# A change to a kernel

A Trainium2 kernel in Tile. Each change is traced through the code before it is run; then its result is given, and at the end why.

## The inputs

From the reference program:

~~~python
D_MODEL = 1024
BATCH = 1
SEQ = 512
DEPTH = 2
D_BRANCH = 512
M_HEADS = 4
M_HEAD_DIM = D_BRANCH // M_HEADS
M_CHUNK = 64
M_CONV = 4
R_BLOCKS = 8
R_BLOCK_DIM = D_BRANCH // R_BLOCKS
R_CONV = 4
R_C = 8.0
A_HEADS = 8
A_HEAD_DIM = D_BRANCH // A_HEADS
IDX_HEADS = 8
IDX_DIM = 64
TOPK_MAX = 256
Q_BLOCK = 128
ROPE_THETA = 10000.0
D_FF = 3 * D_MODEL
FFN_CONV = 3
EPS = 1e-6
IN_SPLITS = (
    2 * D_BRANCH,
    D_BRANCH,
    D_BRANCH,
    M_HEADS,
    M_HEADS,
    D_BRANCH,
    D_BRANCH,
    D_BRANCH,
    D_BRANCH,
    D_BRANCH,
    IDX_HEADS * IDX_DIM,
    IDX_DIM,
    IDX_HEADS,
    3 * D_MODEL,
)
N_IN = sum(IN_SPLITS)
kernel_name = 'hybrid_mlstm_rglru_dsa_trunk'
~~~

The reference program's inputs, by name, type and shape:

~~~text
x: float32 [1, 512, 1024]
positions: int32 [1, 512]
norm_mix: float32 [2, 1024]
w_in: float32 [2, 1024, 8272]
mlstm_conv_w: float32 [2, 4, 1024]
mlstm_conv_b: float32 [2, 1024]
mlstm_i_bias: float32 [2, 4]
mlstm_f_bias: float32 [2, 4]
mlstm_norm: float32 [2, 512]
rglru_conv_w: float32 [2, 4, 512]
rglru_conv_b: float32 [2, 512]
rglru_w_a: float32 [2, 8, 64, 64]
rglru_b_a: float32 [2, 512]
rglru_w_x: float32 [2, 8, 64, 64]
rglru_b_x: float32 [2, 512]
rglru_lambda: float32 [2, 512]
w_branch: float32 [2, 3, 512, 1024]
w_out: float32 [2, 1024, 1024]
norm_ffn: float32 [2, 1024]
ffn_up: float32 [2, 1024, 6144]
ffn_conv_w: float32 [2, 3, 3072]
ffn_conv_b: float32 [2, 3072]
ffn_down: float32 [2, 3072, 1024]
norm_final: float32 [1024]
~~~

## The kernel

This version passes the check below. Parts that the changes do not touch are left out, as marked.

~~~python
from contextlib import ExitStack, nullcontext
from types import SimpleNamespace
import numpy as np
import concourse.bass as bass
import concourse.tile as tile
from concourse import mybir
from concourse._compat import with_exitstack
F32 = mybir.dt.float32
FR = mybir.dt.float32r
BF = mybir.dt.bfloat16
I32 = mybir.dt.int32
AF = mybir.ActivationFunctionType
ALU = mybir.AluOpType
PSUM = bass.MemoryType.PSUM
P = 128
S = 512
D = 1024
NT = S // P
KD = D // P
DFF = 3072
NH = DFF // P
HC = 8
EPS = 1e-6
NEG = -1.0e30
GONE = -3.0e38
OFF = dict(qk=0, v=1024, o=1536, i=2048, f=2052, rx=2056, rg=2568, aq=3080, ak=3592, av=4104,
           qi=4616, ki=5128, w=5192, ga=5200, gb=6224, gc=7248)
C_MW, C_MB, C_RW, C_RB, C_BA, C_BX, C_LAM, C_FW, C_FB, C_IB, C_FBI, C_MN = 0, 32, 40, 56, 60, 64, 68, 72, 144, 168, 169, 170
NCH = 174
K_ID, K_MQ, K_MS, K_INV = 0, 128, 256, 384
NK = 385
SECTIONS = ("mv", "sm", "rx", "qk", "qi", "q", "k", "av", "mo")
@with_exitstack
def tile_trunk(ctx, tc, x, pos, wts, chan, rgw, const, norm_mix, norm_ffn, norm_final, out, depth=2, dbg=None):
    nc = tc.nc
    V, A, T, G = nc.vector, nc.scalar, nc.tensor, nc.gpsimd
    def pool(name, bufs, **kw):
        return ctx.enter_context(tc.tile_pool(name=name, bufs=bufs, **kw))
    one = pool("one", 1)
    wp = pool("wp", 3)
    rawp = pool("rawp", 2)
    slot = pool("slot", 1)
    m1p = pool("m1", 3)
    two = pool("two", 2)
    sml = pool("sml", 2)
    dram = pool("dram", 1, space=bass.MemoryType.DRAM)
    psA = pool("psA", 4, space=PSUM)
    psS = pool("psS", 2, space=PSUM)
    psT = pool("psT", 1, space=PSUM)
    psO = pool("psO", 1, space=PSUM)
    def accA():
        return psA.tile([P, 512], F32, tag="A", name="A")
    def accS():
        return psS.tile([P, 512], F32, tag="s", name="s")
    def accT():
        return psT.tile([P, 512], F32, tag="t", name="t")
    def accO():
        return psO.tile([P, 512], F32, tag="o", name="o")
    def S1(tag, shape=(P, 4, 512), dt=F32):
        return slot.tile(list(shape), dt, tag=tag, name=tag)
    def m1(dt=F32):
        return m1p.tile([P, 512], dt, tag="m1", name="m1")
    def tw(tag, shape=(P, 512), dt=F32):
        return two.tile(list(shape), dt, tag=tag, name=tag)
    xh = one.tile([P, KD, S], FR, name="xh")
    xl = one.tile([P, KD, S], FR, name="xl")
    kst = one.tile([P, NK], F32, name="kst")
    cosT = one.tile([P, S], F32, name="cosT")
    sinT = one.tile([P, S], F32, name="sinT")
    half = one.tile([P, 4], F32, name="half")
    res = {}
    def new_x():
        res["x"] = [S1(g, (P, 2, D)) for g in ("S11", "S12")]
    def X(t, cs=slice(0, D)):
        return res["x"][t // 2][:, t % 2, cs]
    new_x()
    nc.sync.dma_start(out=X(0), in_=x[0:P, :])
    ident = kst[:, K_ID:K_ID + P]
    V.memset(half, -0.5)
    warm = sml.tile([P, 1], F32, tag="rs", name="warm")
    A.activation(out=warm, in_=half[:, 0:1], func=AF.Square)
    wz = S1("S9", (P, 512), BF)
    V.memset(wz, 0.0)
    for _ in range(18):
        T.matmul(accS(), lhsT=wz[:, 0:P], rhs=wz, start=True, stop=True)
    nu = wts.shape[0]
    st = dict(dma=0, spl=0, use=0, slot=0)
    raws, spl, alt = {}, {}, {}
    def dma_to(n):
        while st["dma"] < min(n, nu):
            u = st["dma"]
            r = rawp.tile([P, 1024], F32, tag="raw", name="raw")
            nc.sync.dma_start(out=r, in_=wts[u])
            raws[u] = r
            st["dma"] += 1
    def split_to(n):
        while st["spl"] < min(n, nu):
            u = st["spl"]
            dma_to(u + 1)
            r = raws.pop(u)
            if u in alt:
                both = slot.tile([P, 2, 1024], FR, tag=alt.pop(u), name="wx")
                h, l = both[:, 0, :], both[:, 1, :]
            else:
                h = wp.tile([P, 1024], FR, tag="wh", name="wh")
                l = wp.tile([P, 1024], FR, tag="wl", name="wl")
            with tc.high_priority():
                A.activation(out=h, in_=r, func=AF.Copy)
                V.tensor_tensor(out=l, in0=r, in1=h.bitcast(F32), op=ALU.subtract)
            spl[u] = (h, l)
            st["spl"] += 1
    def unit(ahead=3):
        u = st["use"]
        st["use"] += 1
        split_to(u + ahead)
        dma_to(st["spl"] + 2)
        return spl.pop(u)
    def hl_split(ps, h, l):
        a = A.activation(out=h, in_=ps, func=AF.Copy)
        v = V.tensor_tensor(out=l, in0=ps, in1=h.bitcast(F32), op=ALU.subtract)
        return a, v
    def after(ins):
        return tc.issue_after(getattr(ins, "ins", ins))
    streams = []
    def pump():
        st["slot"] += 1
        for g in list(streams):
            if g[1]:
                with tc.high_priority():
                    r = next(g[0], None)
            else:
                r = next(g[0], None)
            if r is None:
                streams.remove(g)
    def run(g, high=True):
        streams.append((g, high))
    def drain():
        while streams:
            pump()
    def steps(fns, wait=0):
        for _ in range(wait):
            yield 1
        for f in fns:
            f()
            yield 1
    def f_mm(ps, w, b_h, b_l, nk):
        wh, wl = w
        n = 3 * nk
        i = 0
        for k in range(nk):
            for a, b in ((wl, b_h), (wh, b_l)):
                T.matmul(ps, lhsT=a[:, k, :], rhs=b[:, k, :], start=(i == 0), stop=False)
                i += 1
                if i == 12 and n > 12:
                    pump()
        for k in range(nk):
            i += 1
            T.matmul(ps, lhsT=wh[:, k, :], rhs=b_h[:, k, :], start=False, stop=(i == n))
        pump()
    def f_group():
        h, l = unit()
        ps = accA()
        f_mm(ps, (h.rearrange("p (k c) -> p k c", c=P), l.rearrange("p (k c) -> p k c", c=P)), xh, xl, KD)
        return ps
    def f_halves(mid):
        ws = [[w.rearrange("p (k c) -> p k c", c=P) for w in unit()] for _ in range(2)]
        ps = [accA(), accA()]
        for n in range(2):
            ts = slice(n * 256, (n + 1) * 256)
            for i, (w, p) in enumerate(zip(ws, ps)):
                f_mm(p[:, ts], w, xh[:, :, ts], xl[:, :, ts], KD)
                if n == 0:
                    mid[i]()
        return ps
    def t_block(ps, a_h, a_l, ws, t, start, stop):
        i, n, tt = 0, 6 * len(ws), slice(t * P, (t + 1) * P)
        for k0, h, l in ws:
            for j in range(2):
                for a, b in ((a_h, l), (a_l, h), (a_h, h)):
                    i += 1
                    T.matmul(ps, lhsT=a[k0 + j][:, tt], rhs=b[:, j, :], start=(start and i == 1), stop=(stop and i == n))
                    if i == 12 and n > 12:
                        pump()
    def t_units(k0, n, ahead):
        ws = []
        for u in range(n):
            h, l = unit(ahead)
            ws.append((k0 + 2 * u, h.rearrange("p (k c) -> p k c", c=512), l.rearrange("p (k c) -> p k c", c=512)))
        return ws
    def t_section(a_h, a_l, evac, hook=None, spare=()):
        ps = []
        alt.update({st["use"] + 5 + i: tag for i, tag in enumerate(spare)})
        for half_ in range(2):
            ws = t_units(4 * half_, 2, 3)
            for t in range(NT):
                if half_ == 0:
                    ps.append(accA())
                t_block(ps[t], a_h, a_l, ws, t, half_ == 0, half_ == 1)
                if half_ == 1:
                    evac(t, ps[t])
                elif hook and t in hook:
                    hook[t]()
                pump()
                if half_ and spare and t < 2:
                    split_to(st["use"] + 3 + t)
                    dma_to(st["spl"] + 2)
    def t_whole(a_h, a_l, evac, hook=None):
        ws = t_units(0, 4, 1)
        turned = {}
        for t in range(NT):
            ps = accA()
            with after(turned[t - 2]) if t - 2 in turned else nullcontext():
                t_block(ps, a_h, a_l, ws, t, True, True)
            a, v = evac(t, ps)
            if hook:
                turned[t] = hook(t)
            pump()
            with after(a), after(v):
                split_to(st["use"] + t if 0 < t < 3 else 0)
    XH = [xh[:, k, :] for k in range(KD)]
    XL = [xl[:, k, :] for k in range(KD)]
    class Norm:
        def __init__(self, row, tags, first=False):
            self.tags, self.xn, self.first = tags, {}, first
            self.g = slot.tile([P, D], F32, tag="S8", name="grow")
            (nc.sync if first else nc.scalar).dma_start(out=self.g, in_=row.partition_broadcast(P))
        def rows(self, t, sink=None):
            with tc.high_priority():
                xn = slot.tile([P, D], F32, tag=self.tags[t % len(self.tags)], name="xn")
                ss = sml.tile([P, 2], F32, tag="ss", name="ss")
                rs = sml.tile([P, 1], F32, tag="rs", name="rs")
                lo, hi = slice(0, 512), slice(512, D)
                if self.first and t == 0:
                    V.tensor_tensor_reduce(out=xn[:, lo], in0=X(t, lo), in1=X(t, lo), scale=1.0, scalar=0.0,
                                           op0=ALU.mult, op1=ALU.add, accum_out=ss[:, 0:1])
                else:
                    A.activation(out=xn[:, hi], in_=X(t, lo), func=AF.Square, accum_out=ss[:, 0:1])
                V.tensor_tensor(out=xn[:, lo], in0=X(t, lo), in1=self.g[:, lo], op=ALU.mult)
# ... lines 239 to 241 left out
                G.tensor_tensor(out=rs, in0=rs, in1=half[:, 0:1], op=ALU.pow)
                a = A.activation(out=xn[:, lo], in_=xn[:, lo], func=AF.Copy, scale=rs)
                v = V.scalar_tensor_tensor(out=xn[:, hi], in0=X(t, hi), scalar=rs, in1=self.g[:, hi],
                                       op0=ALU.mult, op1=ALU.mult)
                if sink:
                    for cs in (lo, hi):
                        sink(t, cs, xn[:, cs])
            self.xn[t] = xn
            return a, v
        def turn(self, t):
            def f():
                xn = self.xn.pop(t)
                with tc.high_priority():
                    for n in range(2):
                        ps = accS()
                        for c in range(4):
                            k = 4 * n + c
                            ins = T.transpose(ps[:, c * P:(c + 1) * P], xn[:, k * P:(k + 1) * P], ident)
                        self.last = hl_split(ps.rearrange("p (c t) -> p c t", c=4), xh[:, 4 * n:4 * n + 4, t * P:(t + 1) * P],
                                             xl[:, 4 * n:4 * n + 4, t * P:(t + 1) * P])
                return ins
            return f
    def to_F(src, t, H, L):
        ps = accT()
        for c in range(4):
            T.transpose(ps[:, c * P:(c + 1) * P], src[:, c * P:(c + 1) * P], ident)
        p3 = ps.rearrange("p (c t) -> p c t", c=4)
        hl_split(p3, H[:, :, t * P:(t + 1) * P], L[:, :, t * P:(t + 1) * P])
    def rope_tables():
        pi_ = m1(I32)
        nc.scalar.dma_start(out=pi_, in_=pos.partition_broadcast(P))
        ang = tw("th")
        V.tensor_copy(out=ang, in_=pi_)
        V.tensor_scalar(out=ang, in0=ang, scalar1=kst[:, K_INV:K_INV + 1], scalar2=None, op0=ALU.mult)
        tau = 2.0 * np.pi
        parts, rest = [], tau
        for bits in (8, 8, 8):
            e = np.floor(np.log2(rest)) - (bits - 1)
            v = float(np.floor(rest / 2.0 ** e) * 2.0 ** e)
            parts.append(v)
            rest -= v
        parts.append(float(np.float32(rest)))
        magic = 1.5 * 2.0 ** 23
        for sc in (4096.0, 1.0):
            n = tw("g1")
            V.tensor_scalar(out=n, in0=ang, scalar1=float(np.float32(1.0 / (tau * sc))), scalar2=magic,
                            op0=ALU.mult, op1=ALU.add)
            V.tensor_scalar(out=n, in0=n, scalar1=-magic, scalar2=None, op0=ALU.add)
            for v in parts:
                V.scalar_tensor_tensor(out=ang, in0=n, scalar=-v * sc, in1=ang, op0=ALU.mult, op1=ALU.add)
        lim = 3.1415925
        V.tensor_scalar(out=ang, in0=ang, scalar1=lim, scalar2=-lim, op0=ALU.min, op1=ALU.max)
        A.activation(out=sinT, in_=ang, func=AF.Sin)
        V.scalar_tensor_tensor(out=ang, in0=ang, scalar=-1.0, in1=ang, op0=ALU.mult, op1=ALU.min)
        V.tensor_scalar(out=ang, in0=ang, scalar1=float(np.float32(np.pi / 2)), scalar2=None, op0=ALU.add)
        A.activation(out=cosT, in_=ang, func=AF.Sin)
        res["cs"] = dram.tile([2, P, S], F32, name="cs")
        for n, tab in enumerate((cosT, sinT)):
            G.dma_start(out=res["cs"][n], in_=tab)
    def conv(ps, ch, cw, cb, ntap, step):
        acc = m1()
        with tc.high_priority():
            A.activation(out=acc, in_=ps, func=AF.Identity, scale=ch[:, cw + (ntap - 1) * step:cw + (ntap - 1) * step + 1],
                         bias=ch[:, cb:cb + 1])
            for d in range(1, ntap):
                j = ntap - 1 - d
                V.scalar_tensor_tensor(out=acc[:, d:], in0=ps[:, :S - d], scalar=ch[:, cw + j * step:cw + j * step + 1],
                                       in1=acc[:, d:], op0=ALU.mult, op1=ALU.add)
        return acc
    def softplus(sp, lam):
        u, w_, q1 = sp[:, 0, :], sp[:, 1, :], sp[:, 2, :]
        V.scalar_tensor_tensor(out=u, in0=lam, scalar=-1.0, in1=lam, op0=ALU.mult, op1=ALU.max)
        A.activation(out=u, in_=u, func=AF.Exp, scale=-1.0)
        V.tensor_scalar(out=w_, in0=u, scalar1=1.0, scalar2=None, op0=ALU.add)
        V.scalar_tensor_tensor(out=u, in0=w_, scalar=-1.0, in1=u, op0=ALU.add, op1=ALU.subtract)
        V.reciprocal(out=q1, in_=w_)
        V.tensor_tensor(out=u, in0=u, in1=q1, op=ALU.mult)
        A.activation(out=w_, in_=w_, func=AF.Ln)
        V.tensor_tensor(out=w_, in0=w_, in1=u, op=ALU.subtract)
    def rope_pair(place):
        for g in range(2):
            pa = f_group()
            pb = f_group()
            dh, dl = [dram.tile([2, 32, 4, S], F32, tag=n, name=n, bufs=2) for n in ("dh", "dl")]
            for half_, (u, v, op) in enumerate(((pa, pb, ALU.subtract), (pb, pa, ALU.add))):
                a, b = m1(), tw("th", dt=FR)
                b32 = b.bitcast(F32)
                with tc.high_priority():
                    V.tensor_tensor(out=a, in0=u, in1=cosT, op=ALU.mult)
                    V.tensor_tensor(out=b32, in0=v, in1=sinT, op=ALU.mult)
# ... lines 332 to 339 left out
    for l in range(depth):
# ... lines 341 to 354 left out
        ch = two.tile([P, NCH], F32, tag="ch", name="ch")
        nc.scalar.dma_start(out=ch, in_=chan[l])
        e = SimpleNamespace()
        F_ = slice(96, 100)
        R_ = slice(64, 68)
        def sec_mv():
            e.mv = S1("S3", (P, NT, 4, 129))
            V.memset(e.mv[:, :, :, 128:129], 1.0)
            def ev(t, ps):
                with tc.high_priority():
                    A.activation(out=e.mv[:, t, :, 0:128], in_=ps.rearrange("p (h d) -> p h d", h=4), func=AF.Copy)
            t_section(XH, XL, ev, mv_post)
        def sec_sm():
# ... lines 368 to 371 left out
            e.ki = one.tile([P, 2, S], FR, tag="ki", name="ki")
            cs = S1("S10", (P, 3, S))
            kf = cs[:, 2, :]
            smF = one.tile([P, S], F32, tag="wk", name="smF")
# ... lines 376 to 381 left out
            def k_turn():
                a, b = m1(), m1()
                for o0, o1, op in ((0, 32, ALU.subtract), (32, 0, ALU.add)):
                    V.tensor_tensor(out=a[o0:o0 + 32], in0=kf[o0:o0 + 32], in1=cs[o0:o0 + 32, 0, :], op=ALU.mult)
                    V.tensor_tensor(out=b[o0:o0 + 32], in0=kf[o1:o1 + 32], in1=cs[o1:o1 + 32, 1, :], op=ALU.mult)
                    V.tensor_tensor(out=a[o0:o0 + 32], in0=a[o0:o0 + 32], in1=b[o0:o0 + 32], op=op)
                hl_split(a[0:64], e.ki[0:64, 0, :], e.ki[0:64, 1, :])
                G.dma_start(out=e.ki[64:128].bitcast(F32), in_=e.ki[0:64].bitcast(F32))
# ... lines 390 to 417 left out
            e.gd = dram.tile([4, S], F32, name="gd")
# ... lines 419 to 421 left out
            def w_turn():
                pw = accT()
                for t in range(NT):
                    T.transpose(pw[:, 32 * t:32 * t + 32], smF[64:96, t * P:(t + 1) * P], kst[64:96, K_ID + 64:K_ID + 96])
                e.wT = one.tile([P, NT, 8], F32, tag="wT", name="wT")
                V.tensor_scalar(out=e.wT, in0=pw[:, 0:128].rearrange("p (t c) -> p t c", c=32)[:, :, 4:12],
                                scalar1=float(np.float32(8.0 ** -0.5)), scalar2=0.125, op0=ALU.mult, op1=ALU.mult)
            def b_turn():
                pw = accT()
                for j in range(10):
                    T.transpose(pw[:, 4 * j:4 * j + 4], e.Br[R_, j * P:(j + 1) * P], kst[R_, K_ID + 64:K_ID + 68])
                for j in range(4):
                    T.transpose(pw[:, 40 + 4 * j:44 + 4 * j], mm[R_, j * P:(j + 1) * P], kst[R_, K_ID + 64:K_ID + 68])
                e.BT = one.tile([P, 14, 4], F32, tag="BT", name="BT")
                V.tensor_copy(out=e.BT, in_=pw[:, 0:56].rearrange("p (b h) -> p b h", h=4))
            run(steps([w_turn, b_turn, k_turn], 8))
        def sec_qi():
            e.qi = [S1("S4", dt=FR), S1("S5", dt=FR)]
            def place(g, dh, dl):
                t = e.qi[g]
                return (t[0:64], dh), (t[64:128], dl)
            rope_pair(place)
        def sec_q():
            e.q = [S1("S7", dt=FR), S1("S11", dt=FR)]
            def place_q(g, dh, dl):
                t = e.q[g]
                return (t[0:64], dh), (t[64:128], dl)
            def place_k(g, dh, dl):
                if not e.k:
                    while not e.mixed:
                        pump()
                    e.k = [S1("S12", dt=FR), S1("S1", dt=FR)]
                    e.kl = [S1("S2", dt=FR), S1("S10", dt=FR)]
                return [(t[r], d) for t, d in ((e.k[g], dh), (e.kl[g], dl)) for r in (slice(0, 64), slice(64, 128))]
            rope_pair(place_q)
            rope_pair(place_k)
        def sec_av():
            e.av = S1("S6")
            def ev(t, ps):
                with tc.high_priority():
                    A.activation(out=e.av[:, t, :], in_=ps, func=AF.Copy)
            t_section(XH, XL, ev)
        def sec_mo():
            e.yaH, e.yaL = S1("S4", dt=FR), S1("S5", dt=FR)
            mn = sml.tile([P, 4], F32, tag="mn", name="mn")
# ... lines 467 to 482 left out
        def g_scores():
            for t in (1, 2, 3):
                W = (t + 1) * P
# ... lines 486 to 505 left out
        def g_topk():
            for _ in range(3):
# ... lines 508 to 510 left out
                W = (t + 1) * P
                wk = one.tile([P, S], F32, tag="wk", name="wk")
                src = sc
                for i in range(16):
                    m8 = sml.tile([P, 8], F32, tag="m8", name="m8")
# ... lines 516 to 524 left out
                bt = one.tile([P, W], BF, tag=f"bias{t}", name="bias")
# ... lines 526 to 530 left out
        def sec_qk():
            e.qkF = [S1("S1"), S1("S2")]
            for c in range(8):
                ps = f_group()
                acc = conv(ps, ch, C_MW + c, C_MB + c, 4, 8)
                th = tw("th")
                A.activation(out=th, in_=acc, func=AF.Tanh, scale=0.5)
                V.scalar_tensor_tensor(out=e.qkF[c // 4][:, c % 4, :], in0=th, scalar=1.0, in1=acc, op0=ALU.add,
                                       op1=ALU.mult)
        def g_mlstm():
# ... lines 541 to 543 left out
            def num(h, tb, SD):
                po = accO()
                for sb in range(tb + 1):
                    T.matmul(po[:, 0:129], lhsT=SD[:, sb * P:(sb + 1) * P], rhs=e.mv[:, sb, h, :],
                             start=(sb == 0), stop=(sb == tb))
                dd = sml.tile([P, 1], F32, tag="dd", name="dd")
                V.tensor_scalar(out=dd, in0=po[:, 128:129], scalar1=e.BT[:, 10 + tb, h:h + 1], scalar2=None, op0=ALU.max)
                V.scalar_tensor_tensor(out=dd, in0=po[:, 128:129], scalar=-1.0, in1=dd, op0=ALU.mult, op1=ALU.max)
                rc = sml.tile([P, 1], F32, tag="rc", name="rc")
                V.reciprocal(out=rc, in_=dd)
                A.activation(out=e.hn[:, tb, h * P:(h + 1) * P], in_=po[:, 0:128], func=AF.Identity, scale=rc)
            def spread(h):
                mb = tw("g3")
                G.dma_start(out=mb, in_=e.gd[h:h + 1, :].partition_broadcast(P))
                return mb
# ... lines 559 to 561 left out
            for h in range(4):
                mb = nxt
                for tb in range(NT):
# ... lines 565 to 567 left out
                    W = (tb + 1) * P
                    Dt = tw("D")
                    dm = two.tile([P, P], F32, tag="dmb", name="dmb")
# ... lines 571 to 581 left out
                    SD = tw("g2")
# ... lines 583 to 590 left out
            for tb in range(4):
                bs = sml.tile([P, 4, 6], F32, tag="bs", name="bs")
                ba = sml.tile([P, 4, 2], F32, tag="ba", name="ba")
# ... lines 594 to 596 left out
                rs = sml.tile([P, 4], F32, tag="rs4", name="rs4")
                V.tensor_scalar(out=rs, in0=ba[:, :, 1], scalar1=EPS, scalar2=None, op0=ALU.add)
                rp = sml.tile([P, 4], F32, tag="rp4", name="rp4")
# ... lines 600 to 604 left out
        def g_attn():
# ... lines 606 to 610 left out
            while todo or stage1 or stage2:
                if stage2:
# ... lines 613 to 619 left out
                    if hs[-1] == 7:
                        rc = sml.tile([P, 8], F32, tag="rca", name="rca")
# ... lines 622 to 634 left out
                if todo and (todo[0][0] == 0 or st["slot"] >= e.done.get(todo[0][0], 1 << 30) + 1):
                    t, hs = todo.pop(0)
                    if hs[0] == 0:
                        sums[t] = sml.tile([P, 8], F32, tag="sums", name="sums", bufs=3)
                    W, N = (t + 1) * P, max((t + 1) * P, 256)
                    ps, lg, pt = accS(), tw("g1"), tw("g2")
                    mx = sml.tile([P, 2], F32, tag="mx", name="mx")
                    for i, h in enumerate(hs):
                        q = e.q[h // 4][:, h % 4, t * P:(t + 1) * P]
                        T.matmul(ps[:, i * N:(i + 1) * N], lhsT=q, rhs=e.k[h // 4][:, h % 4, :N], start=True, stop=False)
                        T.matmul(ps[:, i * N:(i + 1) * N], lhsT=q, rhs=e.kl[h // 4][:, h % 4, :N], start=False, stop=True)
                    for i in range(len(hs)):
                        V.tensor_tensor_reduce(out=lg[:, i * N:i * N + W], in0=ps[:, i * N:i * N + W], in1=e.bias[t],
                                               scale=-0.125, scalar=3.0e38, op0=ALU.add, op1=ALU.min,
                                               accum_out=mx[:, i:i + 1])
                    for i, h in enumerate(hs):
                        A.activation(out=pt[:, i * N:i * N + W], in_=lg[:, i * N:i * N + W], func=AF.Exp, scale=-1.0,
                                     bias=mx[:, i:i + 1], accum_out=sums[t][:, h:h + 1])
                    stage1.append((t, hs, [pt[:, i * N:] for i in range(len(hs))]))
                yield 1
            e.ycH, e.ycL = S1("S6", dt=FR), S1("S7", dt=FR)
            for t in range(NT):
                to_F(e.yc[:, t, :], t, e.ycH, e.ycL)
                yield 1
        def g_rg(accs, R, U, H):
            hr = S1("S10")
            for c in range(4):
                while c not in accs:
                    yield 1
                pg = accS()
                T.matmul(pg, lhsT=e.rw[:, c, :], rhs=accs[c], start=True, stop=True)
                A.activation(out=R[:, c, :], in_=pg, func=AF.Identity, bias=ch[:, C_BA + c:C_BA + c + 1])
                yield 1
                pg = accS()
                T.matmul(pg, lhsT=e.rw[:, 4 + c, :], rhs=accs[c], start=True, stop=True)
                A.activation(out=U[:, c, :], in_=pg, func=AF.Tanh, scale=0.5, bias=e.bx[:, c:c + 1])
                V.scalar_tensor_tensor(out=U[:, c, :], in0=U[:, c, :], scalar=1.0, in1=accs[c], op0=ALU.add, op1=ALU.mult)
                yield 1
            A.activation(out=R, in_=R, func=AF.Sigmoid)
            yield 1
            for c in range(4):
                A.activation(out=H[:, c, :], in_=R[:, c, :], func=AF.Tanh, scale=e.sp8[:, 0, c:c + 1])
                A.activation(out=R[:, c, :], in_=R[:, c, :], func=AF.Exp, scale=e.sp8[:, 1, c:c + 1])
                sq = tw("sc")
                A.activation(out=sq, in_=R[:, c, :], func=AF.Square)
                V.scalar_tensor_tensor(out=H[:, c, :], in0=sq, scalar=1.0, in1=H[:, c, :], op0=ALU.add, op1=ALU.mult)
# ... lines 681 to 690 left out
        def sec_rx():
            sp = sml.tile([P, 3, 4], F32, tag="sp", name="sp")
            lam = ch[:, C_LAM:C_LAM + 4]
            with after(nrm.last[0]):
                softplus(sp, lam)
            w_ = sp[:, 1, :]
            e.sp8 = sml.tile([P, 2, 4], F32, tag="sp8", name="sp8")
            V.tensor_scalar(out=e.sp8[:, 0, :], in0=lam, scalar1=-1.0, scalar2=0.0, op0=ALU.mult, op1=ALU.max)
            V.tensor_tensor(out=e.sp8[:, 0, :], in0=e.sp8[:, 0, :], in1=w_, op=ALU.add)
            V.tensor_scalar(out=e.sp8[:, 0, :], in0=e.sp8[:, 0, :], scalar1=8.0, scalar2=None, op0=ALU.mult)
            V.tensor_scalar(out=e.sp8[:, 1, :], in0=e.sp8[:, 0, :], scalar1=-1.0, scalar2=None, op0=ALU.mult)
            e.bx = sml.tile([P, 4], F32, tag="bx", name="bx")
            V.tensor_scalar(out=e.bx, in0=ch[:, C_BX:C_BX + 4], scalar1=0.5, scalar2=None, op0=ALU.mult)
            e.rw = S1("S7", (P, 8, P))
            nc.scalar.dma_start(out=e.rw, in_=rgw[l].rearrange("p (a c) -> p a c", c=P))
            e.hr = dram.tile([P, 4, S], F32, name="hr")
            accs = {}
            run(g_rg(accs, S1("S4"), S1("S5"), S1("S6")), False)
            for c in range(4):
                accs[c] = conv(f_group(), ch, C_RW + c, C_RB + c, 4, 4)
        def branch(n, YH, YL):
            ths = {}
            def gate(j):
                pg = f_group()
                th = tw("th")
                with tc.high_priority():
                    A.activation(out=th, in_=pg, func=AF.Tanh, scale=0.5)
                ths[j] = th
            gate(0)
            for j in range(8):
                if j % 2 == 0:
                    ws = [w.rearrange("p (j k c) -> p j k c", j=2, c=P) for w in unit()]
                if j < 7:
                    gate(j + 1)
                pp = accA()
                f_mm(pp, [w[:, j % 2] for w in ws], YH, YL, 4)
                dst = e.mer[j // 4][:, j % 4, :]
                with tc.high_priority():
                    if n == 0:
                        V.scalar_tensor_tensor(out=dst, in0=ths[j], scalar=1.0, in1=pp, op0=ALU.add, op1=ALU.mult)
                    else:
                        tp = m1()
                        V.scalar_tensor_tensor(out=tp, in0=ths[j], scalar=1.0, in1=pp, op0=ALU.add, op1=ALU.mult)
                        V.tensor_tensor(out=dst, in0=dst, in1=tp, op=ALU.add)
                    if n == 2:
                        A.activation(out=MH[j], in_=dst, func=AF.Copy, scale=0.5)
                        V.scalar_tensor_tensor(out=ML[j], in0=dst, scalar=0.5, in1=MH[j].bitcast(F32),
                                               op0=ALU.mult, op1=ALU.subtract)
        e.todo, e.bias, e.k, e.mixed, e.gated = [], {}, None, False, False
        sec_mv()
        sec_sm()
# ... lines 742 to 745 left out
        run(g_scores())
        run(g_topk(), False)
        sec_q()
        sec_av()
        e.gated = sec_mo()
        run(g_attn())
        e.mer = [S1("S3"), S1("S8")]
        branch(0, e.yaH, e.yaL)
        ybH, ybL = S1("S4", dt=FR), S1("S5", dt=FR)
        ge = [tw(n) for n in ("D", "D", "sc", "sc")]
        for c in range(4):
            ps = f_group()
            with tc.high_priority():
                last = A.activation(out=ge[c], in_=ps, func=AF.Copy)
        with tc.high_priority():
            with after(last):
                for c in range(4):
                    A.activation(out=ge[c], in_=ge[c], func=AF.Gelu_apprx_tanh)
            for c in range(4):
                hr = m1()
                G.dma_start(out=hr, in_=e.hr[:, c, :])
                V.tensor_tensor(out=ge[c], in0=ge[c], in1=hr, op=ALU.mult)
                hl_split(ge[c], ybH[:, c, :], ybL[:, c, :])
        branch(1, ybH, ybL)
        if dbg:
            print("streams left", len(streams), st["slot"])
        drain()
        new_x()
        for i in range(2):
            G.dma_start(out=res["x"][i], in_=res["src"][2 * i * P:(2 * i + 2) * P, :].rearrange("(t p) d -> p t d", p=P))
        mhl = [S1(g, dt=FR) for g in ("S4", "S5", "S1", "S2")]
        MH = [mhl[j // 4][:, j % 4, :] for j in range(8)]
        ML = [mhl[2 + j // 4][:, j % 4, :] for j in range(8)]
        branch(2, e.ycH, e.ycL)
        def add_x(n, then=None):
            def ev(t, ps):
                d = X(t, slice(n * 512, (n + 1) * 512))
                with tc.high_priority():
                    V.tensor_tensor(out=d, in0=d, in1=ps, op=ALU.add)
                return then(t) if then else None
            return ev
        nrm = Norm(norm_ffn[l:l + 1, :], ("S9", "S6"))
        t_section(MH, ML, add_x(0), spare=("S7", "S10", "S3"))
        t_whole(MH, ML, add_x(1, nrm.rows), lambda t: nrm.turn(t)())
        ffn_mid = (lambda: 0, lambda: 0)
        tags = (("S4", "S6", "S5", "S9"), ("S1", "S2", "S3", "S7"))
        nch = NH // HC
        for cidx in range(nch):
            tg = tags[cidx % 2]
            hh = [S1(tg[0], dt=FR), S1(tg[1], dt=FR)]
            hl = [S1(tg[2], dt=FR), S1(tg[3], dt=FR)]
            for i in range(HC):
                m = cidx * HC + i
                if m == 0:
                    pg, pu = f_halves(ffn_mid)
                else:
                    pg = f_group()
                acc = conv(pg, ch, C_FW + m, C_FB + m, 3, 24)
                ge = tw("th")
                A.activation(out=ge, in_=acc, func=AF.Gelu_apprx_tanh)
                if m:
                    pu = f_group()
                hd = m1()
                with tc.high_priority():
                    V.tensor_tensor(out=hd, in0=ge, in1=pu, op=ALU.mult)
                hl_split(hd, hh[i // 4][:, i % 4, :], hl[i // 4][:, i % 4, :])
            HH = [hh[i // 4][:, i % 4, :] for i in range(HC)]
            HL = [hl[i // 4][:, i % 4, :] for i in range(HC)]
            end, last = cidx == nch - 1, l == depth - 1
            if end:
                nrm = Norm(norm_final[0:1, :] if last else norm_mix[l + 1:l + 2, :], ("S1", "S2"))
            t_section(HH, HL, add_x(0), spare=("S3", "S7", "S10") if end else ())
            if not end:
                t_section(HH, HL, add_x(1))
            elif not last:
                res["src"] = dram.tile([S, D], F32, name="xs")
                def keep(t):
                    G.dma_start(out=res["src"][t * P:(t + 1) * P, :], in_=X(t))
                    return nrm.rows(t)
                t_whole(HH, HL, add_x(1, keep), lambda t: nrm.turn(t)())
                mv_post = {}
            else:
                def sink(t, cs, xn):
                    nc.sync.dma_start(out=out[t * P:(t + 1) * P, cs], in_=xn)
                t_whole(HH, HL, add_x(1, lambda t: nrm.rows(t, sink)))
def _pack(w_in, w_branch, w_out, ffn_up, ffn_down, depth):
    units = []
    def f_unit(w, cols):
        k = w.shape[0] // P
        return w[:, cols].reshape(k, P, len(cols)).transpose(1, 0, 2).reshape(P, -1)
    def t_units(w, cols):
        for k0 in range(0, w.shape[0], 256):
            units.append(w[k0:k0 + 256, cols].reshape(2, P, 512).transpose(1, 0, 2).reshape(P, 1024))
    for l in range(depth):
        w = w_in[l]
        def r(o, n):
            return np.arange(o, o + n)
        def f_sec(name, n):
            for c in range(n // P):
                units.append(f_unit(w, r(OFF[name] + c * P, P)))
        def rope_sec(name):
            for g in range(2):
                for e in range(2):
                    cols = np.stack([r(OFF[name] + h * 64 + e * 32, 32) for h in range(4 * g, 4 * g + 4)], 1).ravel()
                    units.append(f_unit(w, cols))
        def branch(b, g):
            units.append(f_unit(w, r(OFF[g], P)))
            for j in range(8):
                if j % 2 == 0:
                    wb = w_branch[l, b][:, j * P:(j + 2) * P].reshape(4, P, 2, P).transpose(1, 2, 0, 3)
                    units.append(wb.reshape(P, 1024))
                if j < 7:
                    units.append(f_unit(w, r(OFF[g] + (j + 1) * P, P)))
        sm = np.zeros((D, P), w.dtype)
        sm[:, 0:64] = w[:, OFF["ki"]:OFF["ki"] + 64]
        sm[:, 64:68] = w[:, OFF["i"]:OFF["i"] + 4]
        sm[:, 68:76] = w[:, OFF["w"]:OFF["w"] + 8]
        sm[:, 96:100] = w[:, OFF["f"]:OFF["f"] + 4]
        secs = dict(mv=lambda: t_units(w, r(OFF["v"], 512)), sm=lambda: units.append(f_unit(sm, r(0, P))),
                    qk=lambda: f_sec("qk", 1024), qi=lambda: rope_sec("qi"),
                    q=lambda: rope_sec("aq"), k=lambda: rope_sec("ak"), av=lambda: t_units(w, r(OFF["av"], 512)),
                    mo=lambda: f_sec("o", 512), rx=lambda: f_sec("rx", 512))
        for name in SECTIONS:
            secs[name]()
        branch(0, "ga")
        f_sec("rg", 512)
        branch(1, "gb")
        branch(2, "gc")
        for n in range(2):
            t_units(w_out[l], r(n * 512, 512))
        for c in range(NH // HC):
            for i in range(HC):
                m = c * HC + i
                units.append(f_unit(ffn_up[l], r(m * P, P)))
                units.append(f_unit(ffn_up[l], r(DFF + m * P, P)))
            for n in range(2):
                t_units(ffn_down[l][c * HC * P:(c + 1) * HC * P], r(n * 512, 512))
    return np.ascontiguousarray(np.stack(units))
def _chan(a, depth):
    ch = np.zeros((depth, P, NCH), np.float32)
    def put(c0, v, n):
        ch[:, :, c0:c0 + n] = v.reshape(depth, n, P).transpose(0, 2, 1)
    put(C_MW, a["mlstm_conv_w"], 32)
    put(C_MB, a["mlstm_conv_b"], 8)
    put(C_RW, a["rglru_conv_w"], 16)
    put(C_RB, a["rglru_conv_b"], 4)
    put(C_BA, a["rglru_b_a"], 4)
    put(C_BX, a["rglru_b_x"], 4)
    put(C_LAM, a["rglru_lambda"], 4)
    put(C_FW, a["ffn_conv_w"], 72)
    put(C_FB, a["ffn_conv_b"], 24)
    put(C_MN, a["mlstm_norm"], 4)
    ch[:, 64:68, C_IB] = a["mlstm_i_bias"]
    ch[:, 96:100, C_FBI] = a["mlstm_f_bias"]
    return ch
def _rgw(a, depth):
    w = np.zeros((depth, P, 8, P), np.float32)
    for n, k in enumerate(("rglru_w_a", "rglru_w_x")):
        for b in range(8):
            r0 = 64 * (b % 2)
            w[:, r0:r0 + 64, 4 * n + b // 2, r0:r0 + 64] = a[k][:, b]
    return w.reshape(depth, P, 8 * P)
def _const():
    k = np.zeros((P, NK), np.float32)
    i = np.arange(P)
    k[:, K_ID:K_ID + P] = np.eye(P)
    k[:, K_MQ:K_MQ + P] = np.where(i[None, :] > i[:, None], NEG, 0.0)
    k[:, K_MS:K_MS + P] = np.where(i[None, :] < i[:, None], NEG, 0.0)
    inv = np.float32(10000.0) ** (-np.arange(0, 64, 2, dtype=np.float32) / np.float32(64))
    k[:, K_INV] = inv[i // 4]
    return k
def prepare(inputs, depth):
    a = {k: np.asarray(v) for k, v in inputs.items()}
    return {
        "x": np.ascontiguousarray(a["x"][0]),
        "pos": np.ascontiguousarray(a["positions"]),
        "wts": _pack(a["w_in"], a["w_branch"], a["w_out"], a["ffn_up"], a["ffn_down"], depth),
        "chan": _chan(a, depth),
        "rgw": _rgw(a, depth),
        "const": _const(),
        "norm_mix": np.ascontiguousarray(a["norm_mix"]),
        "norm_ffn": np.ascontiguousarray(a["norm_ffn"]),
        "norm_final": np.ascontiguousarray(a["norm_final"][None, :]),
    }
def kernel(**inputs):
    import concourse.bacc as _bacc
    from concourse.bass_utils import run_bass_kernel_spmd as _run
    depth = 2
    arrays = prepare(inputs, depth)
    nc = _bacc.Bacc("TRN2", target_bir_lowering=False, num_devices=1)
    feeds, args = {}, []
    for name, arr in arrays.items():
        feeds[f"in_{name}_dram"] = arr
        args.append(nc.dram_tensor(f"in_{name}_dram", arr.shape, mybir.dt.from_np(arr.dtype), kind="ExternalInput").ap())
    out = nc.dram_tensor("out_0_dram", (S, D), F32, kind="ExternalOutput").ap()
    with tile.TileContext(nc, schedule_with_timeline_sim=True) as tc:
        tile_trunk(tc, *args, out)
    r = _run(nc, [feeds], core_ids=[0])
    return r.results[0]["out_0_dram"].reshape(1, S, D)
~~~

## The check

Each version is built for the chip and then run in the instruction-level simulator with its race detector on. The run must end, and the outputs must be finite and agree with the reference within bounds. A version can fail by a data race, a semaphore race, a deadlock, NaN or inf, wrong values, a read of memory that it has not written, or a refusal by the build. The simulator fills memory that was never written with NaN and refuses most reads of bytes that still belong to an earlier tile. Tile gives a tile its slot at its first write; tiles of one tag take their slots in the order in which the code first writes them, while other ready work may be reordered; a deadlock over slots is found when the kernel is built. The race detector takes semaphore waits and drains, with what follows from them, as order. Queue order serves between TensorE's matmuls and transposes, except in the row-tile case below; on another engine it does not order a compute instruction's write after an earlier compute instruction's read, whatever the distance. It also counts as data races, when nothing orders them, two engines on one PSUM bank and 32-partition quadrant, reads included; two matmuls from different row tiles of one tiling mode into one bank and quadrant; and two Pool instructions in which different Q7 cores both read or both write the same 16 partitions, the cores being counted from each operand's start partition. A wait on an engine's compute instruction covers its earlier compute instructions. Most reads of SBUF or PSUM bytes last written under another tensor's name are refused, padding included.

## Change 1, to the kernel above

~~~diff
--- before.py
+++ after.py
@@ -29,6 +29,7 @@
 NCH = 174
 K_ID, K_MQ, K_MS, K_INV = 0, 128, 256, 384
 NK = 385
+QUADS = {(0, 4), (1, 0), (1, 4), (2, 0), (2, 4)}
 SECTIONS = ("mv", "sm", "rx", "qk", "qi", "q", "k", "av", "mo")
 @with_exitstack
 def tile_trunk(ctx, tc, x, pos, wts, chan, rgw, const, norm_mix, norm_ffn, norm_final, out, depth=2, dbg=None):
@@ -83,31 +84,64 @@
     V.memset(wz, 0.0)
     for _ in range(18):
         T.matmul(accS(), lhsT=wz[:, 0:P], rhs=wz, start=True, stop=True)
-    nu = wts.shape[0]
+    per = wts.shape[0] // depth
+    plan = []
+    for l in range(depth):
+        u = l * per
+        ffn = u + per - (NH // HC) * 3 * HC
+        plan += [(u + i, None) for i in range(ffn - u)]
+        u = ffn
+        for c in range(NH // HC):
+            for g in range(HC // 2):
+                if (c, 2 * g) in QUADS:
+                    nxt = [(u + 4 + i, None) for i in range(4)]
+                    plan += [(u, o) for o in "abcde"] + nxt[:1] + [(u, o) for o in "fg"] + nxt[1:]
+                elif (c, 2 * g - 2) not in QUADS:
+                    plan += [(u + i, None) for i in range(4)]
+                u += 4
+            plan += [(u + i, None) for i in range(HC)]
+            u += HC
+    nu = len(plan)
     st = dict(dma=0, spl=0, use=0, slot=0)
-    raws, spl, alt = {}, {}, {}
+    raws, spl, alt, quad = {}, {}, {}, {}
     def dma_to(n):
         while st["dma"] < min(n, nu):
-            u = st["dma"]
-            r = rawp.tile([P, 1024], F32, tag="raw", name="raw")
-            nc.sync.dma_start(out=r, in_=wts[u])
-            raws[u] = r
+            i = st["dma"]
+            u, op = plan[i]
+            if op is None:
+                r = rawp.tile([P, 1024], F32, tag="raw", name="raw")
+                nc.sync.dma_start(out=r, in_=wts[u])
+                raws[i] = r
+            elif op in "abcd":
+                k = "abcd".index(op)
+                if k % 2 == 0:
+                    quad[u, k], quad[u, k + 1] = (lambda t: (t[:, 0, :], t[:, 1, :]))(
+                        slot.tile([P, 2, 1024], F32, tag=("S8", "S10")[k // 2], name="quad"))
+                nc.sync.dma_start(out=quad[u, k], in_=wts[u + k])
             st["dma"] += 1
     def split_to(n):
         while st["spl"] < min(n, nu):
-            u = st["spl"]
-            dma_to(u + 1)
-            r = raws.pop(u)
-            if u in alt:
-                both = slot.tile([P, 2, 1024], FR, tag=alt.pop(u), name="wx")
+            i = st["spl"]
+            dma_to(i + 1)
+            u, op = plan[i]
+            if op is None:
+                r, add = raws.pop(i), None
+            else:
+                r, add = {"a": (0, None), "b": (0, 1), "c": (1, 2), "d": (3, None), "e": (0, 2), "f": (2, None),
+                          "g": (0, 3)}[op]
+                r, add = quad[u, r], None if add is None else quad[u, add]
+            if i in alt:
+                both = slot.tile([P, 2, 1024], FR, tag=alt.pop(i), name="wx")
                 h, l = both[:, 0, :], both[:, 1, :]
             else:
                 h = wp.tile([P, 1024], FR, tag="wh", name="wh")
                 l = wp.tile([P, 1024], FR, tag="wl", name="wl")
             with tc.high_priority():
+                if add is not None:
+                    V.tensor_tensor(out=r, in0=r, in1=add, op=ALU.add)
                 A.activation(out=h, in_=r, func=AF.Copy)
                 V.tensor_tensor(out=l, in0=r, in1=h.bitcast(F32), op=ALU.subtract)
-            spl[u] = (h, l)
+            spl[i] = (h, l)
             st["spl"] += 1
     def unit(ahead=3):
         u = st["use"]
@@ -172,6 +206,16 @@
                 if n == 0:
                     mid[i]()
         return ps
+    def q_mm(ps, x, start=True):
+        h, l = [w.rearrange("p (k c) -> p k c", c=2 * P) for w in unit()]
+        for j in range(2):
+            i = 0
+            for k in range(4):
+                for a, b in ((l, 0), (h, 1), (h, 0)):
+                    i += 1
+                    T.matmul(ps[:, j * 256:(j + 1) * 256], lhsT=a[:, k, j * P:(j + 1) * P], rhs=x[b][:, k, :],
+                             start=start and j == 0 and i == 1, stop=j == 1 and i == 12,
+                             skip_group_check=True)
     def t_block(ps, a_h, a_l, ws, t, start, stop):
         i, n, tt = 0, 6 * len(ws), slice(t * P, (t + 1) * P)
         for k0, h, l in ws:
@@ -788,27 +832,82 @@
         t_section(MH, ML, add_x(0), spare=("S7", "S10", "S3"))
         t_whole(MH, ML, add_x(1, nrm.rows), lambda t: nrm.turn(t)())
         ffn_mid = (lambda: 0, lambda: 0)
-        tags = (("S4", "S6", "S5", "S9"), ("S1", "S2", "S3", "S7"))
+        q4 = lambda a, n: a[:, 4 * (n % 2):4 * (n % 2) + 4, 256 * (n // 2):256 * (n // 2) + 256]
+        xq = {n: (q4(xh, n), q4(xl, n)) for n in range(4)}
+        def x_sums():
+            qa, qb = [S1(g, (P, 2, 4, 256)) for g in ("S8", "S10")]
+            a = [qa[:, 0], qa[:, 1], qb[:, 0], qb[:, 1]]
+            for n in (2, 3, 0, 1):
+                V.tensor_tensor(out=a[n], in0=xq[n][0].bitcast(F32), in1=xq[n][1].bitcast(F32), op=ALU.add)
+            for key, g, d, i0, i1, op in (("b", "S1", 3, 2, 3, ALU.subtract), ("c", "S2", 2, 0, 2, ALU.subtract),
+                                          ("e", "S3", 0, 3, 0, ALU.subtract), ("f", "S7", 1, 1, 0, ALU.add)):
+                V.tensor_tensor(out=a[d], in0=a[i0], in1=a[i1], op=op)
+                o = S1(g, (P, 2, 4, 256), dt=FR)
+                hl_split(a[d], o[:, 0], o[:, 1])
+                xq[key] = (o[:, 0], o[:, 1])
+        def hidden(i, m, src, pu):
+            acc = conv(src, ch, C_FW + m, C_FB + m, 3, 24)
+            ge = tw("th")
+            A.activation(out=ge, in_=acc, func=AF.Gelu_apprx_tanh)
+            if pu is None:
+                pu = f_group()
+            hd = m1()
+            with tc.high_priority():
+                V.tensor_tensor(out=hd, in0=ge, in1=pu, op=ALU.mult)
+            hl_split(hd, hh[i // 4][:, i % 4, :], hl[i // 4][:, i % 4, :])
+        def quads(i, m):
+            pa, pc, pd, pb = accT(), accS(), accS(), accO()
+            gt = one.tile([P, 2, S], F32, tag="ki", name="gate")
+            p1, u2, tm = tw("g3"), tw("g1"), tw("g2")
+            up = [tw("D"), tw("D")]
+            three = lambda ps: ps.rearrange("p (j t) -> p j t", j=2)
+            q_mm(pa, xq[0])
+            with tc.high_priority():
+                A.activation(out=p1, in_=pa, func=AF.Copy)
+            q_mm(pc, xq["b"])
+            q_mm(pd, xq["c"])
+            q_mm(pa, xq[1], start=False)
+            with tc.high_priority():
+                A.activation(out=gt[:, :, 0:256], in_=three(pa), func=AF.Copy)
+            q_mm(pb, xq["e"])
+            with tc.high_priority():
+                V.tensor_tensor(out=u2, in0=p1, in1=pb, op=ALU.add)
+                V.tensor_tensor(out=tm, in0=u2, in1=pd, op=ALU.add)
+                for j in range(2):
+                    cs = slice(j * 256, (j + 1) * 256)
+                    V.tensor_tensor(out=up[j][:, 256:512], in0=pc[:, cs], in1=tm[:, cs], op=ALU.subtract)
+            pg = f_group()
+            q_mm(pc, xq["f"], start=False)
+            with tc.high_priority():
+                for j in range(2):
+                    cs = slice(j * 256, (j + 1) * 256)
+                    V.tensor_tensor(out=up[j][:, 0:256], in0=pc[:, cs], in1=u2[:, cs], op=ALU.subtract)
+            q_mm(pd, xq[3], start=False)
+            with tc.high_priority():
+                V.tensor_tensor(out=gt[:, :, 256:512], in0=three(pd), in1=three(u2), op=ALU.add)
+            for j in range(2):
+                hidden(i + j, m + j, gt[:, j, :], up[j])
+            return pg
+        x_sums()
         nch = NH // HC
         for cidx in range(nch):
-            tg = tags[cidx % 2]
-            hh = [S1(tg[0], dt=FR), S1(tg[1], dt=FR)]
-            hl = [S1(tg[2], dt=FR), S1(tg[3], dt=FR)]
-            for i in range(HC):
+            hh = [S1("S4", dt=FR), S1("S6", dt=FR)]
+            hl = [S1("S5", dt=FR), S1("S9", dt=FR)]
+            i, pg = 0, None
+            while i < HC:
                 m = cidx * HC + i
+                if (cidx, i) in QUADS:
+                    pg = quads(i, m)
+                    i += 2
+                    continue
+                pu = None
                 if m == 0:
                     pg, pu = f_halves(ffn_mid)
-                else:
+                elif pg is None:
                     pg = f_group()
-                acc = conv(pg, ch, C_FW + m, C_FB + m, 3, 24)
-                ge = tw("th")
-                A.activation(out=ge, in_=acc, func=AF.Gelu_apprx_tanh)
-                if m:
-                    pu = f_group()
-                hd = m1()
-                with tc.high_priority():
-                    V.tensor_tensor(out=hd, in0=ge, in1=pu, op=ALU.mult)
-                hl_split(hd, hh[i // 4][:, i % 4, :], hl[i // 4][:, i % 4, :])
+                hidden(i, m, pg, pu)
+                pg = None
+                i += 1
             HH = [hh[i // 4][:, i % 4, :] for i in range(HC)]
             HL = [hl[i // 4][:, i % 4, :] for i in range(HC)]
             end, last = cidx == nch - 1, l == depth - 1
@@ -874,10 +973,15 @@
         for n in range(2):
             t_units(w_out[l], r(n * 512, 512))
         for c in range(NH // HC):
-            for i in range(HC):
+            for i in range(0, HC, 2):
                 m = c * HC + i
-                units.append(f_unit(ffn_up[l], r(m * P, P)))
-                units.append(f_unit(ffn_up[l], r(DFF + m * P, P)))
+                if (c, i) in QUADS:
+                    for k, o in ((0, 0), (0, DFF), (D // 2, DFF), (D // 2, 0)):
+                        units.append(f_unit(ffn_up[l][k:k + D // 2], r(o + m * P, 2 * P)))
+                    continue
+                for n in (m, m + 1):
+                    units.append(f_unit(ffn_up[l], r(n * P, P)))
+                    units.append(f_unit(ffn_up[l], r(DFF + n * P, P)))
             for n in range(2):
                 t_units(ffn_down[l][c * HC * P:(c + 1) * HC * P], r(n * 512, 512))
     return np.ascontiguousarray(np.stack(units))
~~~

### Trace

1. The hunks in diff order.
 - `QUADS` names five pairs of hidden blocks.
 - `plan` replaces the unit counter. `dma_to` and `split_to` walk plan indices, load four raw quadrants into slots S8 and S10, and add in place.
 - `q_mm` runs 24 matmuls on one PSUM tile in two 256-column halves.
 - The FFN gains `x_sums` (S8, S10, S1, S2, S3, S7), `hidden` and `quads` (psT, both psS, psO; tags ki, g3, g1, g2, D), and hidden chunks now always take S4, S6, S5, S9.
 - `_pack` packs 512 by 256 quadrants for the pairs in `QUADS`.

2. Plan size. Per chunk `_pack` emits 16 up units and 8 down units, so 3 chunks give 72, and `(NH // HC) * 3 * HC` = 3*24 = 72. In chunk 0, g=0 and g=1 emit 4 entries each. g=2 emits a, b, c, d, e, n0, f, g, n1, n2, n3. g=3 is skipped, since (0, 4) is in `QUADS`. Then come 8 down entries. `u` advances by 4 in every case, so wts indices stay right. In chunk 1, g=0 and g=2 are quads, and g=1 and g=3 are skipped. No two quads are adjacent.

3. Consumption order. `quads` calls `unit` for pa (a), pc (b), pd (c), pa (d), pb (e), then `f_group` (n0), pc (f), pd (g). The returned `pg` serves i+2. Its `hidden` has `pu is None`, takes n1, and the next block takes n2 and n3. n0 to n3 are gate, up, gate, up, as `for n in (m, m + 1)` packs them. `pg = None` after each `hidden` keeps the next block clean. At m=0, `f_halves` takes gate and up, then `hidden` receives both.

4. Weight operands. Quadrants are 0 = G0, 1 = U0, 2 = U1, 3 = G1 (number = contraction half), from `((0, 0), (0, DFF), (D // 2, DFF), (D // 2, 0))`. In-place results: a: G0; b: G0+U0; c: U0+U1; d: G1; e: G0+U0+U1, since quadrant 0 still holds b's sum; f: U1, untouched by c, which wrote quadrant 1; g: e+G1. Each source is DMAed at or before its own index, because `dma_to(i + 1)` precedes the split.

5. x operands. `q4` gives x0 = (k low, t low), x1 = (k high, t low), x2 = (k low, t high), x3 = (k high, t high). The loop gives b = x2-x3, c = x0-x2, e = b-x0, f = x1+e. Is any array overwritten too early? a[3] becomes b before e reads it, as wanted. a[2] is overwritten by c after b read it. a[0] is overwritten by e after c read it. The order holds.

6. Algebra. pa = G0x0, then + G1x1, the low gate half. up high = pc - p1 - pb - pd. pc - pb = (G0+U0)x0 - U1(x2-x3-x0); subtracting G0x0 and (U0+U1)(x0-x2) leaves U0x2 + U1x3. Up low = pc + U1·f - u2: the U1 terms leave U1x1 and the rest leaves U0x0. Gate high = pd + (G0+U0+U1+G1)x3 + u2: x0 cancels, x2 keeps G0, x3 keeps G1. All four quadrants are exact in algebra. Cancellation adds rounding of fp32 size, since sums are formed in fp32 before the high/low split.

7. Unit layout. `f_unit` on 512 rows and 256 columns gives reshape(4, P, 256), transposed to [P, 1024]; `q_mm` reads `(k c)` with c=256 and slices j*128. The output half j holds hidden block m+j and 256 tokens. `three(...)` writes `gt[:, j, 0:256]`, and `up[j][:, ...]` reads the same `cs`. The shapes agree.

8. PSUM bits. Only j=0, i=1 has start. The Trainium skill's PSUM page says that it clears the bits of the whole bank over the written quadrants, so columns 256 to 511 are overwritten by the first j=1 matmul, then added to. Does the second call lose anything? pa, pc and pd use `start=False`, and the bits remain set after stop, which that page says has no effect. The partial reads between are by ScalarE or VectorE and leave the bits alone. They lie between matmuls in traced order on the same tile, so Tile orders the read after the first call and the later matmul after the read. Adding to the kept partial is intended.

9. Banks. pc and pd take both psS slots, pa takes psT, pb psO. `f_group` in the middle uses psA and pumps, but `drain()` emptied `streams` before the FFN, and no printed FFN line runs a generator. Nothing within a `quads` call asks for a third psS slot. No slot cycle appears there.

10. Slots S8 and S10. grow (S8) and the spare weights (S7, S10, S3) are last read in the first `t_whole`; `x_sums` comes after. Could a quadrant DMA claim S8 before qa? The quad begins at FFN index 8; entering the FFN only two units are split and `dma_to` runs to `spl + 2`. So `x_sums` writes first. Between quads (1,0) and (1,4) the next a sits 11 entries on; its DMA is traced once spl reaches 10, after g at 7 was split. The final Norm claims S8 after every quad has been used.

11. Slots S1, S2, S3, S7. MH and ML leave S1 and S2 before `x_sums`. Last reads of b, c, e, f are in `quads` (2,4). The Norm tags S1 and S2 and the spare S3, S7, S10 are claimed afterwards; alt keys start at use+5, while lookahead has reached only use+2 when the section begins. Chunk 1 rewrites S4 only after the previous `t_section` is traced, and its first gate matmuls do not need that slot.

12. wp ring of three. In `quads`, splitting index n needs the slot of n-3, whose matmuls are traced earlier. For pa's second call the TensorE waits for the p1 copy, which depends only on a's matmuls. The D pair, g1, g2 and g3 are released by `hidden` or by the sums before their next use; ki is rewritten only after `conv` read `gt`. No cycle.

13. Operand rules and sizes. Each new `tensor_tensor` has at most one PSUM input. S8 and S10 tiles are 2*1024*4 = 8192 bytes, as `mer` and `hr` already are. gt is 2*512*4 = 4096, the size of `e.ki`. No new tag appears. Both halves of `gt` and `up` are written before `hidden` reads whole rows, and `x_sums` reads xh and xl after all four turns.

14. Weighing. No fault was found in order, slots, algebra or initial data. The riskiest access is the resumed accumulation in pc and pd after a mid-group read; `q_mm(pc, xq["f"], start=False)` on the same tile, with the bits still set, closes it. What remains is `skip_group_check=True` as a builder keyword, and the tolerance for the sums. The forecast is that this version passes.

Verdict before the run: it passes the check (chance of passing: 85 in 100).

### Result

The version passed the check.

## Why change 1 passed

A near version deadlocked:

~~~text
DeadlockException: Deadlock detected!
Tile S8_5006 (needed by I-5010, InstTensorTensor from kernel.py::840) is waiting for a slot of tag 'S8' (without tag= or offset=, a tile's tag is its name) of pool 'slot' (bufs=1); all of that tag's slots are held by quad_4891.
Tile quad_5032 (needed by I-5033, InstDMACopy from kernel.py::120) is waiting for a slot of tag 'S10' of pool 'slot' (bufs=1); all of that tag's slots are held by S10_5007.
Tile raw_5267 (needed by I-5268, InstDMACopy from kernel.py::113) is waiting for a slot of tag 'raw' (without tag= or offset=, a tile's tag is its name) of pool 'rawp' (bufs=2); all of that tag's slots are held by raw_5144, raw_5232.
[cut]
~~~

From that version to this one:

~~~diff
--- before.py
+++ after.py
@@ -30,5 +30,5 @@
 K_ID, K_MQ, K_MS, K_INV = 0, 128, 256, 384
 NK = 385
-QUADS = {(0, 2), (1, 0), (1, 2), (2, 0), (2, 2)}
+QUADS = {(0, 4), (1, 0), (1, 4), (2, 0), (2, 4)}
 SECTIONS = ("mv", "sm", "rx", "qk", "qi", "q", "k", "av", "mo")
 @with_exitstack
@@ -207,5 +207,5 @@
                     mid[i]()
         return ps
-    def q_mm(ps, x, start=True, stop=True):
+    def q_mm(ps, x, start=True):
         h, l = [w.rearrange("p (k c) -> p k c", c=2 * P) for w in unit()]
         for j in range(2):
@@ -215,5 +215,6 @@
                     i += 1
                     T.matmul(ps[:, j * 256:(j + 1) * 256], lhsT=a[:, k, j * P:(j + 1) * P], rhs=x[b][:, k, :],
-                             start=start and i == 1, stop=stop and i == 12)
+                             start=start and j == 0 and i == 1, stop=j == 1 and i == 12,
+                             skip_group_check=True)
     def t_block(ps, a_h, a_l, ws, t, start, stop):
         i, n, tt = 0, 6 * len(ws), slice(t * P, (t + 1) * P)
@@ -888,4 +889,5 @@
                 hidden(i + j, m + j, gt[:, j, :], up[j])
             return pg
+        x_sums()
         nch = NH // HC
         for cidx in range(nch):
@@ -907,6 +909,4 @@
                 pg = None
                 i += 1
-                if m == 0:
-                    x_sums()
             HH = [hh[i // 4][:, i % 4, :] for i in range(HC)]
             HL = [hl[i // 4][:, i % 4, :] for i in range(HC)]
~~~

The weak point is the order of first writes on the one-slot tags S8 and S10, shared by `x_sums` and the raw quadrants. In this version `x_sums()` runs before the first FFN `unit`. At that moment DMA lookahead has reached only FFN entries 0 and 1, and the first "a" is entry 8.

In the near version "a" was entry 4. `f_halves` calls `unit` twice at m = 0. The first call splits to 3, and `dma_to(st["spl"] + 2)` then covers entry 4, so the quadrant tile took S8 before `x_sums`.

The message matches. `for n in (2, 3, 0, 1)` writes S10 first, so S10_5007 holds S10 while S8_5006 waits for quad_4891. That tile is freed only after "e" and "g", which add quadrants from S10. Their tile, quad_5032, waits for S10_5007. S10_5007 cannot be freed, because `a[2] = a[0] - a[2]` needs the S8 half. The raw tile's wait is likely a consequence.

The rule comes from the build message and Tile's slot order: each tag has one slot, given in written order of first writes. By count, either the early `x_sums()` or the later first quad alone would break this cycle; neither was run alone.

On a chip. No chip run of this version is shown, and a pass in the simulator leaves that open.

The trace in hindsight. Step 10 decided it: it asked whether a quadrant DMA could claim S8 before `qa`, which is exactly the near version's cycle. Its count is false: "`dma_to` runs to `spl + 2`". The last `t_units` call reaches FFN count 2, and the bare `split_to` in `t_whole` adds only `dma_to(i + 1)`, so DMA and split both stand at 2. The conclusion stands.

Step 11 is false in "MH and ML leave S1 and S2": MH is in S4 and S5, and only ML is in S1 and S2.

Step 14 calls the resumed accumulation the riskiest access; the slot order was at least as tight. The pass settles its doubts about `skip_group_check=True` and the tolerance.

To carry over. When DMA lookahead first writes tiles in single-slot tags that other code also uses, count how far the lookahead has run at each first write, and check that two tags are not taken in opposite orders.
